# A change to a kernel

A Trainium2 kernel in Tile for eight cores. Each change is traced through the code before it is run; then its result is given, and at the end why.

## The inputs

From the reference program:

~~~python
D_MODEL = 1024
BATCH = 1
SEQ = 512
DEPTH = 2
HEAD_DIM = 64
GRID_W = 64
NA_HEADS = 4
NA_WIN_ROWS = 8
NA_WIN_COLS = 16
DIL_HEADS = 6
DIL_PATTERNS = ((128, 1), (512, 4), (2048, 16))
DIL_Q_BLOCK = 128
CONV_CH = 384
CONV_WIDTH = 31
ROPE_THETA = 10000.0
NORM_EPS = 1e-6
NEG_INF = -1e30
NA_W = NA_HEADS * HEAD_DIM
DIL_W = DIL_HEADS * HEAD_DIM
D_MIX = NA_W + DIL_W + CONV_CH
D_IN = 4 * NA_W + 4 * DIL_W + 3 * CONV_CH
kernel_name = "hybrid_na_dilated_conformer_block"
_drawn_inputs = setup_float32
def setup_float32(seed: int = 0) -> dict:
    key = jax.random.key(0)
    ks = jax.random.split(key, 13)
    f32 = jnp.float32
    x = jax.random.normal(ks[0], (BATCH, SEQ, D_MODEL), f32)
    norm_g = 1.0 + 0.01 * jax.random.normal(ks[1], (DEPTH, D_MODEL), f32)
    w_in = jax.random.normal(ks[2], (DEPTH, D_MODEL, D_IN), f32) * D_MODEL ** -0.5
    na_rpb = 0.02 * jax.random.normal(ks[3], (DEPTH, NA_HEADS, 2 * NA_WIN_ROWS - 1, 2 * NA_WIN_COLS - 1), f32)
    conv_w = jax.random.normal(ks[4], (DEPTH, CONV_WIDTH, CONV_CH), f32) * CONV_WIDTH ** -0.5
    conv_b = 0.01 * jax.random.normal(ks[5], (DEPTH, CONV_CH), f32)
    conv_ln_g = 1.0 + 0.01 * jax.random.normal(ks[6], (DEPTH, CONV_CH), f32)
    conv_ln_b = 0.01 * jax.random.normal(ks[7], (DEPTH, CONV_CH), f32)
    pw_w = jax.random.normal(ks[8], (DEPTH, CONV_CH, CONV_CH), f32) * CONV_CH ** -0.5
    pw_b = 0.01 * jax.random.normal(ks[9], (DEPTH, CONV_CH), f32)
    w_out = jax.random.normal(ks[10], (DEPTH, D_MIX, D_MODEL), f32) * D_MIX ** -0.5
    final_g = 1.0 + 0.01 * jax.random.normal(ks[11], (D_MODEL,), f32)
    return {"x": x, "norm_g": norm_g, "w_in": w_in, "na_rpb": na_rpb, "conv_w": conv_w,
            "conv_b": conv_b, "conv_ln_g": conv_ln_g, "conv_ln_b": conv_ln_b, "pw_w": pw_w,
            "pw_b": pw_b, "w_out": w_out, "final_g": final_g}
def setup_float32(seed=0):
    import zlib
    import numpy as np
    out = dict(_drawn_inputs(seed))
    spreads = {}
    factors = {'norm_g': 8.0,
     'na_rpb': 8.0,
     'conv_b': 8.0,
     'conv_ln_g': 8.0,
     'conv_ln_b': 8.0,
     'pw_b': 8.0,
     'final_g': 5.652}
    for name, (base, spread) in spreads.items():
        noise = np.random.default_rng([zlib.crc32(name.encode()), seed]).standard_normal(out[name].shape)
        drawn = base * np.exp(spread * noise) if base else spread * noise
        out[name] = __import__('jax').numpy.asarray(drawn.astype(out[name].dtype))
    for name, factor in factors.items():
        out[name] = (out[name] * factor).astype(out[name].dtype)
    return out
def setup_inputs():
    return {k: jnp.asarray(v).astype(jnp.bfloat16) for k, v in setup_float32(0).items()}
~~~

## The kernel

This version passes the check below.

~~~python
import numpy as np
import ml_dtypes
import concourse.bass as bass
from concourse import mybir
BF = mybir.dt.bfloat16
F32 = mybir.dt.float32
F32R = mybir.dt.float32r
HF = mybir.dt.float16
AF = mybir.ActivationFunctionType
ALU = mybir.AluOpType
AX = mybir.AxisListType
G8 = [list(range(8))]
NEG = -1e30
EPS = 1e-6
UNIT = float(np.log(2.0) / 53)
D, S, HD = 1024, 512, 64
TOK = 64
ORDER = ("""
ABa ABb ho QKa thb u2a QKb u2b bsh conv t2 t1 CG cv1:A cv2:A mix thg fp0 cga kf:A cgb qf fp1 Bt0
sendC S2 Bt1 SH S0 waitC qst S3 S1 A3 thsh qsm Z0 qsf A0 GK E3 A1 E0 cb R3 E1 R0 mu T3 ks1 T0 C3:A
Z1 cc A2 csq Z2 thf R1 Z3 E2 ks2 ss T1 vt:A ms R2 Ss pow C0:A V3 As C1:A V0 gs Es V1 T2 dg gsh rb
C2:A Rs res yn Ts yg V2 Cs:A yf tny Vs act sendY ysh pw sendS hb waitY yc out1 waitS yk4 out2 out3
""".split(), """
QKa ABa ho ABb SH thb CG qst u2b thsh u2a QKb thg gsh cgb GK t1 cga t2 mix ks2 conv kf:A ks1 qf thf
gs S0 cv1:A S1 cv2:A A0 S2 qsm Z0 sendC A2 qsf E0 Z1 A1 E2 S3 waitC res cb E1 Ss A3 mu Z2 cc E3 R1
Z3 As T1 csq vt:A R3 ss Es ms R2 T3 pow R0 C3:A T2 Rs T0 C2:A dg V3 C0:V C1:A rb Ts yn V2 Cs:A yg V1
V0 Vs tny yf ysh act sendY sendS pw hb waitY out1 yc waitS yk4 out2 out3
""".split())
TB = (0, 1, 2)
BANK = (
    dict(zab=0, zqk=1, cps=2, zcg=3, qmp=4, fp0=5, fp1=6, S2=0, zsh=1, S0=2, S3=3, S1=4, qsm=5,
         zv=6, zgk=5, mu=3, P3=2, P0=4, ss=3, P1=2, Ss=0, P2=3, rb=6, xo=4, Ps=0, pwp=2),
    dict(zqk=0, zab=1, zsh=2, zcg=3, zgk=4, qmp=5, cps=6, S0=1, S1=2, S2=3, qsm=0, zv=5, S3=4,
         xo=6, Ss=1, mu=0, P1=3, ss=2, P3=4, P2=0, P0=1, rb=5, Ps=2, pwp=4),
)
def input_shard_spec():
    every = ("core_a", "core_b", "hbm")
    return {
        "x": (None, every, None),
        "conv_w": (None, None, every),
    }
def _tables():
    bf = ml_dtypes.bfloat16
    ident = np.eye(128, dtype=np.float32)
    mix = np.zeros((128, 128), np.float32)
    for d in range(64):
        sw = (d + 32) % 64
        mix[d, d] = 1
        mix[64 + sw, d] = 1
        mix[sw, 64 + d] = 1
        mix[64 + d, 64 + d] = 1
    pair = np.zeros((128, 128), np.float32)
    for p in range(128):
        pair[p, p] = 1
        pair[p, (p + 64) % 128] = 1
    idb = np.zeros((128, 48), np.float32)
    for c in range(48):
        idb[c, c] = 1
        idb[64 + c, c] = 1
    flip = np.zeros((128, 128), np.float32)
    for q in range(64):
        flip[q, 63 - q] = 1
        flip[64 + q, 127 - q] = 1
    swap = np.zeros((128, 128), np.float32)
    for p in range(128):
        swap[p, 64 * (p // 64) + (p % 64 + 32) % 64] = 1
    consts = np.concatenate([ident, mix, pair, idb, flip, swap], axis=1).astype(bf)
    inv = 10000.0 ** (-np.arange(32, dtype=np.float64) * 2.0 / 64)
    ang = np.arange(S, dtype=np.float64)[None, :] * inv[:, None]
    rot = np.stack([np.concatenate([np.cos(ang)] * 2, 0),
                    np.concatenate([np.sin(ang), -np.sin(ang)], 0)], 1).astype(np.float32)
    p = np.arange(128)[:, None]
    u = np.arange(1024)[None, :]
    delta = u - p - 448
    m = ((np.abs(delta) <= 64).astype(int)
         + ((np.abs(delta) <= 256) & (delta % 4 == 0)).astype(int)
         + (delta % 16 == 0).astype(int))
    dil = np.array([7.6e31, 0.0, -53.0, -84.0])[m].astype(bf)
    c = np.arange(64)
    cs = np.clip(c - 8, 0, 48)
    j = np.arange(64)
    win = (j[None, :] >= cs[:, None]) & (j[None, :] < cs[:, None] + 16)
    na = np.tile(np.where(win, 0.0, 7.6e31), (2, 16)).astype(bf)
    cmt = np.stack([na] * 4 + [dil] * 4).reshape(1024, 1024)
    bst = np.stack([dil[:, 448 - 128 * (r % 4):960 - 128 * (r % 4)] for r in range(8)]).reshape(1024, S)
    sel = np.zeros((8, 128, 4), np.float32)
    sel[:4] = (0, 1, 0, -1)
    sel[4:] = (1, 0, 0, 0)
    return consts, rot, cmt, bst, sel.reshape(1024, 4)
def kernel(tc, ins, outs):
    nc = tc.nc
    pid = nc.partition_id()
    consts_np, rot_np, cm_np, bst_np, sel_np = _tables()
    consts_d = nc.inline_tensor(consts_np, name="consts_d")
    rot_d = nc.inline_tensor(rot_np, name="rot_d")
    cm_d = nc.inline_tensor(cm_np, name="cm_d")
    bst_d = nc.inline_tensor(bst_np, name="bst_d")
    sel_d = nc.inline_tensor(sel_np, name="sel_d")
    rpbs = nc.dram_tensor("rpbs", [2, 640], BF)
    out = outs[0][0]
    V, A, P_, T = nc.vector, nc.scalar, nc.gpsimd, nc.tensor
    sbp = tc.sbuf_pool(name="sb", bufs=1)
    wkp = tc.sbuf_pool(name="wk", bufs=1)
    psp = tc.psum_pool(name="ps", bufs=1)
    with sbp as sb, wkp as wk, psp as ps, tc.manual_schedule():
        def psum(b, name="pz"):
            return ps.tile([128, S], F32, name=name, tag=f"b{b}", bufs=1)
        x_own = sb.tile([64, D], BF, name="x_own")
        nc.sync.dma_start(x_own[:], ins["x"][0])
        cst = sb.tile([128, 688], BF, name="cst")
        nc.sync.dma_start(cst[:], consts_d[:])
        ident, mix, pair, idb = cst[:, 0:128], cst[:, 128:256], cst[:, 256:384], cst[:, 384:432]
        flip = cst[:, 432:560]
        rts = sb.tile([64, 2, S], F32, name="rts")
        nc.sync.dma_start(rts[:], rot_d[:])
        gT = sb.tile([128, 2, 8], BF, name="gT")
        with nc.allow_non_contiguous_dma(reason="small vectors"):
            nc.sync.dma_start(gT[:], ins["norm_g"].rearrange("l (p m) -> p l m", p=128))
        sel = sb.tile([128, 4], F32, name="sel")
        wd = [sb.tile([31, 48], BF, name=f"wd{l}") for l in range(2)]
        nc.sync.dma_start(wd[0][:], ins["conv_w"][0])
        W = []
        for l in range(2):
            W.append(dict(
                qk=sb.tile([128, 8, 128], BF, name=f"wqk{l}"),
                gk=sb.tile([128, 8, 128], BF, name=f"wgk{l}"),
                v=sb.tile([128, 8, 128], BF, name=f"wv{l}"),
                sh=sb.tile([128, 8, 128], BF, name=f"wsh{l}"),
                ab=sb.tile([128, 8, 112], BF, name=f"wab{l}"),
                cg=sb.tile([128, 8, 64], BF, name=f"wcg{l}"),
                wo=sb.tile([128, 8, D], BF, name=f"wo{l}"),
                pw=sb.tile([128, 3, 384], BF, name=f"wpw{l}"),
            ))
            P_.memset(W[l]["ab"][:, :, 48:64], 0.0)
            P_.memset(W[l]["cg"][:, :, 48:64], 0.0)
        hi = pid // 4
        blk = pid % 4
        def fullcol(jj):
            return bass.ds(pid * 64 + hi * (768 + 128 * jj) + 256 * jj, 64)
        def shcol(jj):
            return bass.ds(hi * 64 + (1024 + 256 + 384 * jj), 64)
        def load(l, *names, eng=nc.sync):
            wi = ins["w_in"][l].rearrange("(p m) c -> p m c", p=128)
            w = W[l]
            wo = ins["w_out"][l]
            for n in names:
                cols = dict(qk=(fullcol(0), fullcol(1)), gk=(fullcol(3), shcol(1)), v=(fullcol(2), shcol(2)),
                            sh=(shcol(0), shcol(3))).get(n)
                if cols:
                    eng.dma_start(w[n][:, :, 0:64], wi[:, :, cols[0]])
                    eng.dma_start(w[n][:, :, 64:128], wi[:, :, cols[1]])
                elif n == "ab":
                    nc.sync.dma_start(w["ab"][:, :, 0:48], wi[:, :, bass.ds(pid * 48 + 2560, 48)])
                    nc.sync.dma_start(w["ab"][:, :, 64:112], wi[:, :, bass.ds(pid * 48 + 2944, 48)])
                elif n == "cg":
                    nc.sync.dma_start(w["cg"][:, :, 0:48], wi[:, :, bass.ds(pid * 48 + 3328, 48)])
                elif n == "pw":
                    nc.sync.dma_start(w["pw"][:], ins["pw_w"][l].rearrange("(p j) n -> p j n", p=128))
                elif n == "wo1":
                    nc.sync.dma_start(w["wo"][:, 4, :], wo[512:640, :])
                    nc.sync.dma_start(w["wo"][:, 5:8, :], wo[640:1024, :].rearrange("(p j) d -> p j d", p=128))
                elif n == "wo2":
                    nc.sync.dma_start(w["wo"][:, 0:4, :], wo[0:512, :].rearrange("(p k) d -> p k d", p=128))
                elif n == "rg":
                    src = rpbs[l:l + 1, :]
                    ap = bass.AP(tensor=src.tensor, offset=src.offset + 80 - 79, ap=[[1, 64], [31, 17], [1, 64]])
                    nc.sync.dma_start(rg[l][:], ap)
                elif n == "prm":
                    with nc.allow_non_contiguous_dma(reason="small vectors"):
                        for i, nm in enumerate(("conv_b", "conv_ln_g", "conv_ln_b", "pw_b")):
                            nc.sync.dma_start(prm_b[:, :, i, :], ins[nm].rearrange("l (p j) -> p l j", p=128))
                elif n == "cm":
                    nc.sync.dma_start(cm[:], cm_d[bass.ds(pid * 128, 128)])
                elif n == "bst":
                    nc.sync.dma_start(bst[:], bst_d[bass.ds(pid * 128, 128)])
                elif n == "fg":
                    for hh in range(2):
                        nc.sync.dma_start(fgb[64 * hh:64 * hh + 64, :],
                                          ins["final_g"][512 * hh:512 * hh + 512].unsqueeze(0).to_broadcast([64, 512]))
                elif n == "sel":
                    nc.sync.dma_start(sel[:], sel_d[bass.ds(pid * 128, 128)])
                elif n == "wd1":
                    nc.sync.dma_start(wd[1][:], ins["conv_w"][1])
                else:
                    raise KeyError(n)
        zpad = sb.tile([2, 2, 80], BF, name="zpad")
        prm_b = sb.tile([128, 2, 4, 3], BF, name="prm_b")
        prm = sb.tile([128, 2, 4, 3], F32, name="prm")
        rt = sb.tile([128, 2, S], F32, name="rt")
        rtq = sb.tile([64, 2, 128], F32, name="rtq")
        cm = sb.tile([128, 1024], BF, name="cm")
        bst = sb.tile([128, S], BF, name="bst")
        bsh = sb.tile([128, S], F32, name="bsh")
        rg = [sb.tile([64, 17, 64], BF, name=f"rg{l}") for l in range(2)]
        Bt = [sb.tile([128, 1024], F32, name=f"Bt{l}") for l in range(2)]
        fgb = sb.tile([128, S], BF, name="fgb")
        gate = sb.tile([1, 8], HF, name="gate")
        gate_d = nc.dram_tensor("gate_d", [1, 8], HF)
        ngate = [0]
        def hold(src):
            g = ngate[0]
            ngate[0] += 1
            P_.tensor_copy(gate[:, g:g + 1], src)
            nc.sync.dma_start(gate_d[:, g:g + 1], gate[:, g:g + 1])
        V.memset(zpad[:], 0.0)
        onesh = sb.tile([128, 128], HF, name="onesh")
        V.memset(onesh[:], 1.0)
        onesw = sb.tile([128, S], HF, name="onesw")
        V.memset(onesw[:], 1.0)
        load(0, "qk")
        load(0, "ab", "sel")
        mhalf = sb.tile([128, 1], F32, name="mhalf")
        V.memset(mhalf[:], -0.5)
        ones = sb.tile([128, 128], BF, name="ones")
        V.memset(ones[:], 1.0)
        onesf = sb.tile([64, 128], F32, name="onesf")
        V.memset(onesf[:], 1.0)
        u2 = [sb.tile([112, 272], HF, name=f"u2{l}") for l in range(2)]
        wqt = [sb.tile([128, 2, 16], BF, name=f"wqt{l}") for l in range(2)]
        Wc = [sb.tile([112, 16, 112], BF, name=f"wc{l}") for l in range(2)]
        for l in range(2):
            V.memset(u2[l][:], 0.0)
            V.memset(wqt[l][:], 0.0)
            V.memset(Wc[l][:, :, 48:64], 0.0)
        def warm_up(n):
            if not n:
                return
            warm = psum(6)
            for i in range(n):
                T.matmul(warm[:], onesh[:], onesw[:], start=True, stop=True)
        warm_up(9)
        xs = wk.tile([64, 4], F32, name="xs")
        xsq = wk.tile([64, D], BF, name="xsq")
        A.activation(xsq[:, 0:512], x_own[:, 0:512], AF.Square, accum_out=xs[:, 0:1])
        V.tensor_tensor_reduce(xsq[:, 512:1024], x_own[:, 512:1024], x_own[:, 512:1024], 1.0, 0.0,
                               ALU.mult, ALU.add, xs[:, 1:2])
        V.tensor_tensor(xs[:, 2:3], xs[:, 0:1], xs[:, 1:2], ALU.add)
        V.tensor_scalar(xs[:, 2:3], xs[:, 2:3], 1.0 / D, EPS, ALU.mult, ALU.add)
        P_.tensor_tensor(xs[:, 3:4], xs[:, 2:3], mhalf[0:64, :], ALU.pow)
        P_.dma_start(bass.AP(tensor=rpbs.tensor if hasattr(rpbs, "tensor") else rpbs, offset=0,
                            ap=[[640, 2], [545, 2], [1, 80]]), zpad[:])
        P_.dma_start(rpbs[:, 80:545],
                    ins["na_rpb"].rearrange("l h a b -> l h (a b)")[:, bass.ds(blk, 1), :]
                    .rearrange("l h n -> l (h n)"))
        gTf = sb.tile([128, 2, 8], F32, name="gTf")
        V.tensor_copy(gTf[:], gT[:])
        identf = sb.tile([64, 64], F32, name="identf")
        V.tensor_copy(identf[:], ident[0:64, 0:64])
        identr = sb.tile([128, 128], F32R, name="identr")
        V.tensor_copy(identr[:], ident)
        identh = sb.tile([128, 128], HF, name="identh")
        A.copy(identh[:], ident)
        mixr = sb.tile([128, 128], F32R, name="mixr")
        A.copy(mixr[:], mix)
        swapr = sb.tile([128, 128], F32R, name="swapr")
        A.copy(swapr[:], cst[:, 560:688])
        dgh = wk.tile([64, 64], BF, name="dgh")
        V.tensor_scalar(dgh[:], ident[0:64, 0:64], xs[:, 3:4], None, ALU.mult)
        dgl = wk.tile([64, 64], BF, name="dgl")
        V.scalar_tensor_tensor(dgl[:], ident[0:64, 0:64], xs[:, 3:4], dgh[:], ALU.mult, ALU.subtract)
        xn = psum("o")[:].rearrange("p (m t) -> p m t", m=8)
        for m in range(8):
            T.matmul(xn[:, m, :], x_own[:, m::8], dgh[:], start=True, stop=False)
            T.matmul(xn[:, m, :], x_own[:, m::8], dgl[:], start=False, stop=True)
        halves = [slice(0, 4), slice(4, 8)]
        def gather_h(l, mine):
            h = sb.tile([128, 8, 8, 64], HF, name=f"h{l}")
            with tc.collective(replica_groups=G8, shared_outs=[h[:]], sems=2) as cc:
                for i, ms_ in enumerate(halves):
                    cc.remote_dma_broadcast_einops(h[:, ms_], mine[:, ms_], remote_sem=cc.sems[i],
                                                   repeat="R p m t -> S p m R t")
                hold(mine[0:1, 4, 0:1])
                for i, ms_ in enumerate(halves):
                    cc.wait_inc(cc.sems[i], 16, acquire=[h[:, ms_]])
            return h
        flips = sb.tile([64, 64], BF, name="flips")
        def build_wc(l):
            wtp = psum(5)
            T.matmul(wtp[0:48, 0:31], wd[l][:], ident[0:31, 0:31], start=True, stop=True)
            wtp = wtp[0:48]
            q = wqt[l]
            V.tensor_scalar(q[0:48, 0, :], wtp[:, 0:31:2], 0.5, None, ALU.mult)
            V.tensor_scalar(q[64:112, 0, 0:15], wtp[:, 1:31:2], 0.5, None, ALU.mult)
            V.tensor_scalar(q[0:48, 1, 1:16], wtp[:, 1:31:2], 0.5, None, ALU.mult)
            V.tensor_scalar(q[64:112, 1, :], wtp[:, 0:31:2], 0.5, None, ALU.mult)
            for p in range(2):
                V.tensor_tensor(Wc[l][:, :, 64 * p:64 * p + 48],
                                               idb[0:112].unsqueeze(1).to_broadcast([112, 16, 48]),
                                               q[0:112, p, :].unsqueeze(2).to_broadcast([112, 16, 48]), ALU.mult)
        def bias_mm(l, hh, b):
            fp = psum(b, "fp")
            for half in range(2):
                r0 = 8 * hh + 1 - half
                T.matmul(fp[64 * half:64 * half + 64, :], flips[:],
                         rg[l][:, r0:r0 + 8, :].rearrange("p a b -> p (a b)"), start=True, stop=True)
            return fp
        def bias_add(l, hh, fp):
            c5 = slice(512 * hh, 512 * hh + 512)
            V.scalar_tensor_tensor(Bt[l][:, c5], cm[:, c5], UNIT, fp[:], ALU.mult, ALU.add)
        def sum_rows(src, b):
            ss = psum(b, "ss")
            for i, a in enumerate(src):
                T.matmul(ss[0:64, 0:1], a, ones[:, 0:1], start=(i == 0), stop=(i == len(src) - 1))
            return ss
        def rstd(ss, scale, ms):
            V.tensor_scalar(ms[:, 0:1], ss[0:64, 0:1], scale, EPS, ALU.mult, ALU.add)
        def rpow(ms):
            P_.tensor_tensor(ms[:, 1:2], ms[:, 0:1], mhalf[0:64, :], ALU.pow)
        def rdiag(ms):
            dg = wk.tile([64, 64], F32, name="dg")
            V.tensor_scalar(dg[:], identf[:], ms[:, 1:2], None, ALU.mult)
            return dg
        def rbcast(dg, b):
            rb = psum(b, "rb")
            T.matmul(rb[:, 0:64], onesf[:], dg[:], start=True, stop=True)
            return rb
        mine0 = wk.tile([128, 8, 64], HF, name="mine0")
        for ms_ in halves:
            V.tensor_tensor(mine0[:, ms_], xn[:, ms_], gTf[:, 0, ms_].unsqueeze(2).to_broadcast([128, 4, 64]), ALU.mult)
        h = gather_h(0, mine0)
        V.tensor_scalar(rt[0:64, 0, :], rts[:, 0, :], sel[0:64, 0:1], sel[0:64, 1:2], ALU.mult, ALU.add)
        A.activation(rt[64:128, 0, :], rts[:, 0, :], AF.Identity, scale=sel[0:64, 0:1], bias=sel[0:64, 1:2])
        V.tensor_scalar(rt[0:64, 1, :], rts[:, 1, :], sel[0:64, 0:1], None, ALU.mult)
        A.activation(rt[64:128, 1, :], rts[:, 1, :], AF.Copy, scale=sel[0:64, 0:1])
        V.tensor_scalar(flips[:], flip[0:64, 0:64], sel[0:64, 3:4], None, ALU.mult)
        warm_up(13)
        build_wc(0)
        load(0, "rg", "cm", "gk", "cg", "v", "sh", "bst", "wd1", "prm", "pw", "wo1", "wo2")
        for l in range(2):
            w = W[l]
            hf = h[:].rearrange("p m r t -> p m (r t)")
            def zmm(z, wt, ms_):
                for m in ms_:
                    T.matmul(z, wt[:, m, :], hf[:, m, :], start=(m == 0), stop=(m == 7))
            t1 = wk.tile([128, S], F32R, name="t1")
            t2 = wk.tile([128, S], F32R, name="t2")
            qf = wk.tile([64, S], F32R, name="qf")
            kf = wk.tile([64, S], F32R, name="kf")
            ho = wk.tile([128, 8, 128], HF, name="ho")
            thb = wk.tile([112, S], F32, name="thb")
            thg = wk.tile([128, 256], F32, name="thg")
            csrc = wk.tile([48, 8, 128], HF, name="csrc")
            crec = wk.tile([128, 3, 128], HF, name="crec")
            cb = wk.tile([128, 3, 64], HF, name="cb")
            ccn = wk.tile([128, 3, 64], F32, name="ccn")
            csq = wk.tile([128, 3, 64], BF, name="csq")
            yn = wk.tile([128, 3, 64], F32, name="yn")
            tny = wk.tile([128, 3, 64], F32, name="tny")
            act = wk.tile([128, 3, 64], HF, name="act")
            hb = wk.tile([128, 3, 64], F32, name="hb")
            yc = wk.tile([128, 3, 64], HF, name="yc")
            lms = wk.tile([64, 2], F32, name="lms")
            ks = wk.tile([128, S], F32R, name="ks")
            qst = wk.tile([128, 128], F32R, name="qst")
            qsf = wk.tile([128, 128], F32R, name="qsf")
            thf = wk.tile([64, S], F32, name="thf")
            gs = wk.tile([64, S], F32, name="gs")
            thsh = wk.tile([128, 128], F32, name="thsh")
            gsh = wk.tile([64, 128], F32, name="gsh")
            vt = wk.tile([128, 4, 128], HF, name="vt")
            yf = wk.tile([64, 8, 64], HF, name="yf")
            yr = wk.tile([128, 4, 64], HF, name="yr")
            ysh = wk.tile([64, 128], HF, name="ysh")
            yshr = wk.tile([64, 8, 128], HF, name="yshr")
            yk4 = wk.tile([128, 64], HF, name="yk4")
            o = psum("o")
            P = {}
            X = {}
            def bk(n):
                if n not in P:
                    P[n] = psum(BANK[l][n], n)
                return P[n]
            def cp(e, out_, in_):
                if e == "A":
                    A.copy(out_, in_)
                else:
                    V.tensor_copy(out_, in_)
            def gated(out_, th, z):
                V.scalar_tensor_tensor(out_, th, 1.0, z, ALU.add, ALU.mult)
            def lnb(i):
                return prm[:, l, i, :].unsqueeze(2).to_broadcast([128, 3, 64])
            def st_Z(t):
                for m in range(8):
                    T.matmul(bk("zv")[:, 128 * t:128 * t + 128], hf[:, m, 128 * t:128 * t + 128], w["v"][:, m, :],
                             start=(m == 0), stop=(m == 7))
            def st_CG():
                for m in range(8):
                    for hh in range(2):
                        T.matmul(bk("zcg")[64 * hh:64 * hh + 64, 0:256], w["cg"][:, m, :],
                                 hf[:, m, 256 * hh:256 * hh + 256], start=(m == 0), stop=(m == 7))
            def st_cg(hh):
                rows = slice(64 * hh, 64 * hh + 48)
                gated(csrc[:, 4 * hh:4 * hh + 4, 64:128], thg[rows, :].rearrange("p (s t) -> p s t", t=64),
                      bk("zcg")[rows, 0:256].rearrange("p (s t) -> p s t", t=64))
            def st_conv():
                for jj in range(16):
                    T.matmul(bk("cps")[0:112, 0:256], Wc[l][:, jj, :], u2[l][:, jj:jj + 256],
                             start=(jj == 0), stop=(jj == 15))
            def st_cv(e, ph):
                cp(e, csrc[:, :, ph:64:2], bk("cps")[64 * ph:64 * ph + 48, 0:256].rearrange("p (s t) -> p s t", t=32))
            def st_SH():
                for m in range(8):
                    T.matmul(bk("zsh")[:, 0:128], w["sh"][:, m, :], ho[:, m, :], start=(m == 0), stop=(m == 7))
            def st_mix():
                T.matmul(bk("qmp")[:], identr[:], t1[:], start=True, stop=False)
                T.matmul(bk("qmp")[:], swapr[:], t2[:], start=False, stop=True)
            def st_qst():
                V.tensor_tensor(qst[0:64, :], bk("zsh")[0:64, 0:128], rtq[:, 0, :], ALU.mult)
                V.tensor_tensor(qst[64:128, :], bk("zsh")[0:64, 0:128], rtq[:, 1, :], ALU.mult)
            def q_of(u):
                return qsf[:] if u == "s" else qf[:, 128 * int(u):128 * int(u) + 128]
            def st_S(u):
                T.matmul(bk("S" + u)[:], q_of(u), ks[:] if u == "s" else kf[:], start=True, stop=True)
            def st_A(u):
                bias = bsh[:] if u == "s" else Bt[l][:, 448 - 128 * int(u):960 - 128 * int(u)]
                X["sc" + u] = wk.tile([128, S], F32, name="sc", bufs=3)
                X["st" + u] = wk.tile([128, 4], F32, name="st", bufs=6)
                V.tensor_tensor_reduce(X["sc" + u][:], bk("S" + u)[:], bias, 1.0, 3e38, ALU.add, ALU.min,
                                       X["st" + u][:, 1:2])
            def st_E(u):
                st = X["st" + u]
                X["pr" + u] = wk.tile([128, S], HF, name="pr", bufs=5)
                A.activation(X["pr" + u][:], X["sc" + u][:], AF.Exp, bias=st[:, 1:2], scale=-1.0, accum_out=st[:, 2:3])
            def st_R(u):
                st = X["st" + u]
                V.reciprocal(st[:, 3:4], st[:, 2:3])
                X["dg" + u] = wk.tile([128, 128], HF, name="dgn", bufs=5)
                V.tensor_scalar(X["dg" + u][:], identh[:], st[:, 3:4], 0.5, ALU.mult, ALU.mult)
            def st_T(u):
                for t in range(4):
                    T.matmul(bk("P" + u)[:, 128 * t:128 * t + 128], X["pr" + u][:, 128 * t:128 * t + 128],
                             X["dg" + u][:], start=True, stop=True)
            def st_C(e, u):
                X["pT" + u] = wk.tile([128, S], HF, name="pT", bufs=5)
                cp(e, X["pT" + u][:], bk("P" + u)[:])
            def st_V(u):
                v0 = 64 if u == "s" else 0
                oT = o[64:128, 0:128] if u == "s" else o[0:64, 128 * int(u):128 * int(u) + 128]
                for t in range(4):
                    T.matmul(oT, vt[:, t, v0:v0 + 64], X["pT" + u][:, 128 * t:128 * t + 128],
                             start=(t == 0), stop=(t == 3))
            def st_sendC():
                X["cc"] = cc = tc.collective(replica_groups=G8, shared_outs=[crec[:]], sems=1)
                X["c"] = cc = cc.__enter__()
                cc.remote_dma_broadcast_einops(
                    crec[:], csrc[:],
                    remote_sem=cc.sems[0], rearrange="R (i j) S f -> S (R i) j f", sizes={"i": 16, "j": 3})
                if l == 0:
                    hold(csrc[0:1, 0, 0:1])
                    load(1, "rg", "qk", "ab", "gk")
                    P_.tensor_copy(prm[:], prm_b[:])
            def st_waitC():
                X["c"].wait_inc(X["c"].sems[0], 16, acquire=[crec[:]])
                X["cc"].__exit__(None, None, None)
            def st_sendY():
                X["cc"] = cc = tc.collective(replica_groups=G8, shared_outs=[yr[:], yshr[:]], sems=2)
                X["c"] = cc = cc.__enter__()
                cc.remote_dma_broadcast_einops(
                    yr[:], yf[:],
                    remote_sem=cc.sems[0], rearrange="R (i k) S t -> S (R i) k t", sizes={"i": 16, "k": 4})
            def st_sendS():
                cc = X["c"]
                cc.remote_dma_broadcast_einops(yshr[:], ysh[:], remote_sem=cc.sems[1], repeat="R p t -> S p R t")
                if l == 0:
                    hold(ysh[0:1, 0:1])
                    load(1, "cg", "v", "sh")
            def st_waitY():
                X["c"].wait_inc(X["c"].sems[0], 16, acquire=[yr[:]])
            def st_waitS():
                X["c"].wait_inc(X["c"].sems[1], 16, acquire=[yshr[:]])
                X["cc"].__exit__(None, None, None)
            def st_yk4():
                yfl = yshr[:].rearrange("p r t -> p (r t)")
                P_.tensor_copy(yk4[0:64, :], yfl[:, bass.ds(pid * 64, 64)])
                P_.tensor_copy(yk4[64:128, :], yfl[:, bass.ds(pid * 64 + 512, 64)])
            def st_mu():
                for jj in range(3):
                    T.matmul(bk("mu")[:, 0:64], onesh[:], cb[:, jj, :], start=(jj == 0), stop=(jj == 2))
            def st_pw():
                for jo in range(3):
                    for jj in range(3):
                        T.matmul(bk("pwp")[:, 64 * jo:64 * jo + 64], w["pw"][:, jj, jo::3], act[:, jj, :],
                                 start=(jj == 0), stop=(jj == 2))
            def st_yg():
                for jj in range(3):
                    V.tensor_scalar(yn[:, jj, :], yn[:, jj, :], prm[:, l, 1, jj:jj + 1], prm[:, l, 2, jj:jj + 1],
                                    ALU.mult, ALU.add)
            def st_hb():
                for jj in range(3):
                    V.tensor_scalar(hb[:, jj, :], bk("pwp")[:, 64 * jj:64 * jj + 64], 0.5, prm[:, l, 3, jj:jj + 1],
                                    ALU.mult, ALU.add)
            def st_res():
                xo = bk("xo")
                if l == 0:
                    for m in range(8):
                        T.matmul(xo[:, 64 * m:64 * m + 64], x_own[:, m::8], ident[0:64, 0:64], start=m == 0,
                                 stop=False, skip_group_check=True)
                else:
                    for hh in range(2):
                        rows = slice(64 * hh, 64 * hh + 64)
                        first = True
                        for xx in (xhi, xlo):
                            for m in range(8):
                                T.matmul(xo[rows, m::8], xx[:, m, :], ident[:, rows], start=first, stop=False,
                                         skip_group_check=True)
                                first = False
            def st_bsh():
                P_.tensor_copy(rtq[:], rts[:, :, bass.ds(blk * 128, 128)])
                P_.tensor_scalar(bsh[:], bst[:], UNIT, None, ALU.mult)
            def yt(k):
                return yr[:, k, :] if k < 4 else yk4[:] if k == 4 else yc[:, k - 5, :]
            def st_out(ks_):
                xo = bk("xo")
                if l == 0:
                    for m in range(8):
                        for k in ks_:
                            T.matmul(xo[:, 64 * m:64 * m + 64], w["wo"][:, k, m::8], yt(k), start=False,
                                     stop=k == 7, skip_group_check=True)
                else:
                    for k in ks_:
                        for hh in range(2):
                            rows = slice(64 * hh, 64 * hh + 64)
                            T.matmul(xo[rows, :], yt(k), w["wo"][:, k, 512 * hh:512 * hh + 512], start=False,
                                     stop=(k == 7), skip_group_check=True)
            steps = dict(
                QKa=lambda: zmm(bk("zqk")[:], w["qk"], range(4)), QKb=lambda: zmm(bk("zqk")[:], w["qk"], range(4, 8)),
                ABa=lambda: zmm(bk("zab")[0:112], w["ab"], range(4)),
                ABb=lambda: zmm(bk("zab")[0:112], w["ab"], range(4, 8)),
                GK=lambda: zmm(bk("zgk")[:], w["gk"], range(8)), CG=st_CG, SH=st_SH, mix=st_mix, conv=st_conv,
                t1=lambda: V.tensor_tensor(t1[:], bk("zqk")[:], rt[:, 0, :], ALU.mult),
                t2=lambda: V.tensor_tensor(t2[:], bk("zqk")[:], rt[:, 1, :], ALU.mult),
                ho=lambda: P_.tensor_copy(ho[:], hf[:, :, bass.ds(blk * 128, 128)]),
                qf=lambda: A.activation(qf[:], bk("qmp")[0:64, :], AF.Copy, scale=-0.125),
                kf=lambda e: cp(e, kf[:], bk("qmp")[64:128, :]),
                thb=lambda: A.activation(thb[64:112, :], bk("zab")[64:112, :], AF.Tanh, scale=0.5),
                u2a=lambda: gated(u2[l][0:48, 8:264], thb[64:112, 1::2], bk("zab")[0:48, 1::2]),
                u2b=lambda: gated(u2[l][64:112, 7:263], thb[64:112, 0::2], bk("zab")[0:48, 0::2]),
                thg=lambda: A.activation(thg[:], bk("zcg")[:, 0:256], AF.Tanh, scale=0.5),
                cga=lambda: st_cg(0), cgb=lambda: st_cg(1),
                cv1=lambda e: st_cv(e, 0), cv2=lambda e: st_cv(e, 1),
                qst=st_qst,
                qsm=lambda: T.matmul(bk("qsm")[:, 0:128], mixr[:], qst[:], start=True, stop=True),
                qsf=lambda: A.activation(qsf[:], bk("qsm")[:, 0:128], AF.Copy, scale=-0.125),
                thsh=lambda: A.activation(thsh[64:128, :], bk("zsh")[64:128, 0:128], AF.Tanh, scale=0.5),
                gsh=lambda: gated(gsh[:], thsh[64:128, :], bk("zsh")[64:128, 0:128]),
                ks1=lambda: V.tensor_tensor(ks[0:64, :], bk("zgk")[64:128, :], rts[:, 0, :], ALU.mult),
                ks2=lambda: V.tensor_tensor(ks[64:128, :], bk("zgk")[64:128, :], rts[:, 1, :], ALU.mult),
                thf=lambda: A.activation(thf[:], bk("zgk")[0:64, :], AF.Tanh, scale=0.5),
                gs=lambda: gated(gs[:], thf[:], bk("zgk")[0:64, :]),
                vt=lambda e: cp(e, vt[:].rearrange("p t c -> p (t c)"), bk("zv")[:]),
                sendC=st_sendC, waitC=st_waitC, sendY=st_sendY, sendS=st_sendS, waitY=st_waitY, waitS=st_waitS,
                yk4=st_yk4, res=st_res, bsh=st_bsh,
                cb=lambda: V.tensor_tensor(cb[:], crec[:, :, 0:64], lnb(0), ALU.add),
                mu=st_mu,
                cc=lambda: V.scalar_tensor_tensor(ccn[:], bk("mu")[:, 0:64].unsqueeze(1).to_broadcast([128, 3, 64]),
                                                  -1.0 / 384, cb[:], ALU.mult, ALU.add),
                csq=lambda: A.activation(csq[:], ccn[:], AF.Square),
                ss=lambda: P.update(ss=sum_rows([csq[:, jj, :] for jj in range(3)], BANK[l]["ss"])),
                ms=lambda: rstd(P["ss"], 1.0 / 384, lms), pow=lambda: rpow(lms),
                dg=lambda: X.update(dg=rdiag(lms)),
                rb=lambda: P.update(rb=rbcast(X["dg"], BANK[l]["rb"])),
                yn=lambda: V.tensor_tensor(yn[:], ccn[:], P["rb"][:, 0:64].unsqueeze(1).to_broadcast([128, 3, 64]),
                                           ALU.mult),
                yg=st_yg,
                tny=lambda: A.activation(tny[:], yn[:], AF.Tanh, scale=0.5),
                act=lambda: gated(act[:], tny[:], yn[:]), pw=st_pw, hb=st_hb,
                yc=lambda: V.scalar_tensor_tensor(yc[:], hb[:], 0.5, crec[:, :, 64:128], ALU.mult, ALU.mult),
                yf=lambda: V.tensor_tensor(yf[:].rearrange("p s t -> p (s t)"), o[0:64, :], gs[:], ALU.mult),
                ysh=lambda: V.tensor_tensor(ysh[:], o[64:128, 0:128], gsh[:], ALU.mult),
                out1=lambda: st_out(range(4)), out2=lambda: st_out((4,)), out3=lambda: st_out((5, 6, 7)),
            )
            for hh in range(2):
                steps[f"fp{hh}"] = lambda hh=hh: P.update({f"fp{hh}": bias_mm(l, hh, BANK[l][f"fp{hh}"])})
                steps[f"Bt{hh}"] = lambda hh=hh: bias_add(l, hh, P[f"fp{hh}"])
            for t in range(4):
                steps[f"Z{t}"] = lambda t=t: st_Z(t)
            for u in "0123s":
                for f, n in ((st_S, "S"), (st_A, "A"), (st_E, "E"), (st_R, "R"), (st_T, "T"), (st_V, "V")):
                    steps[n + u] = lambda f=f, u=u: f(u)
                steps["C" + u] = lambda e, u=u: st_C(e, u)
            for name in ORDER[l]:
                n, _, e = name.partition(":")
                if e:
                    steps[n](e)
                else:
                    steps[n]()
            xo = P["xo"]
            if l == 0:
                x1 = xo[:].rearrange("p (m t) -> p m t", m=8)
                for hh in range(2):
                    P[f"fp{hh}"] = bias_mm(1, hh, TB[hh])
                sq = wk.tile([128, 8, 64], BF, name="sq")
                for ms_ in halves:
                    A.activation(sq[:, ms_], x1[:, ms_], AF.Square)
                xg = wk.tile([128, 8, 64], F32, name="xg")
                V.tensor_tensor(xg[:], x1, gTf[:, 1, :].unsqueeze(2).to_broadcast([128, 8, 64]), ALU.mult)
                xms = wk.tile([64, 2], F32, name="xms")
                ss = sum_rows([sq[:, m, :] for m in range(8)], TB[2])
                rstd(ss, 1.0 / D, xms)
                rpow(xms)
                bias_add(1, 0, P["fp0"])
                warm_up(5)
                rb = rbcast(rdiag(xms), TB[2])
                mine1 = wk.tile([128, 8, 64], HF, name="mine1")
                for ms_ in halves:
                    V.tensor_tensor(mine1[:, ms_], xg[:, ms_], rb[:, 0:64].unsqueeze(1).to_broadcast([128, 4, 64]), ALU.mult)
                h = gather_h(1, mine1)
                xhi = sb.tile([128, 8, 64], BF, name="xhi")
                A.copy(xhi[:], x1)
                xlo = sb.tile([128, 8, 64], BF, name="xlo")
                V.tensor_tensor(xlo[:], x1, xhi[:], ALU.subtract)
                bias_add(1, 1, P["fp1"])
                load(1, "pw", "wo1", "wo2", "fg")
                build_wc(1)
                warm_up(12)
            else:
                fsq = wk.tile([128, S], BF, name="fsq")
                fst = wk.tile([128, 4], F32, name="fst")
                A.activation(fsq[:], xo[:], AF.Square, accum_out=fst[:, 0:1])
                fsb = wk.tile([128, 2], BF, name="fsb")
                V.tensor_copy(fsb[:, 0:1], fst[:, 0:1])
                V.tensor_tensor(fsb[:, 1:2], fst[:, 0:1], fsb[:, 0:1], ALU.subtract)
                fss = psum(TB[2], "fss")
                T.matmul(fss[:, 0:1], pair, fsb[:, 0:1], start=True, stop=False)
                T.matmul(fss[:, 0:1], pair, fsb[:, 1:2], start=False, stop=True)
                V.tensor_scalar(fst[:, 1:2], fss[:, 0:1], 1.0 / D, EPS, ALU.mult, ALU.add)
                P_.tensor_tensor(fst[:, 2:3], fst[:, 1:2], mhalf[:, 0:1], ALU.pow)
                fo = wk.tile([128, S], BF, name="fo")
                V.scalar_tensor_tensor(fo[:], xo[:], fst[:, 2:3], fgb[:], ALU.mult, ALU.mult)
                fall = sb.tile([128, 8, S], BF, name="fall")
                with tc.collective(replica_groups=G8, shared_outs=[fall[:]], sems=1) as cc:
                    cc.remote_dma_broadcast_einops(fall[:], fo[:], remote_sem=cc.sems[0], repeat="R p f -> S p R f")
                    cc.wait_inc(cc.sems[0], 16, acquire=[fall[:]])
                for hh in range(2):
                    eng = nc.sync if hh else nc.scalar
                    eng.dma_start(out[:, 512 * hh:512 * hh + 512].rearrange("(r t) f -> t r f", r=8),
                                  fall[64 * hh:64 * hh + 64])
~~~

## The check

Each version is built for the chip and then run in the instruction-level simulator with its race detector on. The run must end, and the outputs must be finite and agree with the reference within bounds. A version can fail by a data race, a semaphore race, a deadlock, NaN or inf, wrong values, a read of memory that it has not written, or a refusal by the build. The simulator fills memory that was never written with NaN and refuses most reads of bytes that still belong to an earlier tile. Tile gives a tile its slot at its first write; tiles of one tag take their slots in the order in which the code first writes them, while other ready work may be reordered; a deadlock over slots is found when the kernel is built. The race detector takes semaphore waits and drains, with what follows from them, as order. Queue order serves between TensorE's matmuls and transposes, except in the row-tile case below; on another engine it does not order a compute instruction's write after an earlier compute instruction's read, whatever the distance. It also counts as data races, when nothing orders them, two engines on one PSUM bank and 32-partition quadrant, reads included; two matmuls from different row tiles of one tiling mode into one bank and quadrant; and two Pool instructions in which different Q7 cores both read or both write the same 16 partitions, the cores being counted from each operand's start partition. A wait on an engine's compute instruction covers its earlier compute instructions. Most reads of SBUF or PSUM bytes last written under another tensor's name are refused, padding included.

## Change 1, to the kernel above

~~~diff
--- before.py
+++ after.py
@@ -16,22 +16,23 @@
 D, S, HD = 1024, 512, 64
 TOK = 64
 ORDER = ("""
-ABa ABb ho QKa thb u2a QKb u2b bsh conv t2 t1 CG cv1:A cv2:A mix thg fp0 cga kf:A cgb qf fp1 Bt0
-sendC S2 Bt1 SH S0 waitC qst S3 S1 A3 thsh qsm Z0 qsf A0 GK E3 A1 E0 cb R3 E1 R0 mu T3 ks1 T0 C3:A
-Z1 cc A2 csq Z2 thf R1 Z3 E2 ks2 ss T1 vt:A ms R2 Ss pow C0:A V3 As C1:A V0 gs Es V1 T2 dg gsh rb
-C2:A Rs res yn Ts yg V2 Cs:A yf tny Vs act sendY ysh pw sendS hb waitY yc out1 waitS yk4 out2 out3
+ABa ABb ho QKa thb u2b QKb u2a conv t1 t2 CG cv1:A cv2:A mix thg fp0 cga kf:A cgb SH qf Bt0 sendC
+fp1 thsh bsh S0 qst S3 Bt1 S1 S2 Z0 A0 waitC Z1 A2 E0 Z2 A1 E2 Z3 A3 qsm E1 GK R2 R0 qsf E3 R1 cb
+vt:A gsh R3 mu T2 ks1 T0 C2:A T3 ks2 T1 C0:A cc Ss C1:V csq res thf As ss V1 C3:A V0 ms gs Es pow V3
+V2 dg Rs rb yf Ts yn Cs:A sendY yg Vs tny ysh act sendS waitY pw out1 hb waitS yk4 yc out2 out3a
+out3b
 """.split(), """
-QKa ABa ho ABb SH thb CG qst u2b thsh u2a QKb thg gsh cgb GK t1 cga t2 mix ks2 conv kf:A ks1 qf thf
-gs S0 cv1:A S1 cv2:A A0 S2 qsm Z0 sendC A2 qsf E0 Z1 A1 E2 S3 waitC res cb E1 Ss A3 mu Z2 cc E3 R1
-Z3 As T1 csq vt:A R3 ss Es ms R2 T3 pow R0 C3:A T2 Rs T0 C2:A dg V3 C0:V C1:A rb Ts yn V2 Cs:A yg V1
-V0 Vs tny yf ysh act sendY sendS pw hb waitY out1 yc waitS yk4 out2 out3
+ABa QKa ho QKb GK t2 t1 ABb thf gs mix thb ks1 SH qf u2a CG thsh u2b kf:A qst gsh conv ks2 thg cga
+cgb S1 cv2:A S3 cv1:A A1 S0 S2 sendC A0 qsm Z0 E1 A2 Z1 qsf waitC Z2 A3 E2 Ss cb E0 As mu Z3 E3 cc
+res R1 R2 csq T1 Es R3 ss T2 R0 T3 vt:A ms Rs T0 pow C3:A Ts C0:A dg V3 C1:V C2:A rb V0 Cs:A yn V2
+yg V1 Vs yf tny ysh act sendY sendS pw waitY hb out1 waitS yk4 yc out2 out3
 """.split())
-TB = (0, 1, 2)
+TB = (0, 1, 4)
 BANK = (
-    dict(zab=0, zqk=1, cps=2, zcg=3, qmp=4, fp0=5, fp1=6, S2=0, zsh=1, S0=2, S3=3, S1=4, qsm=5,
-         zv=6, zgk=5, mu=3, P3=2, P0=4, ss=3, P1=2, Ss=0, P2=3, rb=6, xo=4, Ps=0, pwp=2),
-    dict(zqk=0, zab=1, zsh=2, zcg=3, zgk=4, qmp=5, cps=6, S0=1, S1=2, S2=3, qsm=0, zv=5, S3=4,
-         xo=6, Ss=1, mu=0, P1=3, ss=2, P3=4, P2=0, P0=1, rb=5, Ps=2, pwp=4),
+    dict(zab=0, zqk=1, cps=2, zcg=3, qmp=4, fp0=5, zsh=6, fp1=0, S0=1, S3=2, S1=3, S2=4, zv=5,
+         qsm=0, zgk=1, mu=4, P2=3, P0=2, P3=0, P1=6, Ss=5, xoA=3, xoB=2, ss=4, rb=6, Ps=5, pwp=4),
+    dict(zab=0, zqk=1, zgk=2, qmp=3, zsh=4, zcg=5, cps=6, S1=1, S3=0, S0=3, S2=4, qsm=2, zv=5,
+         Ss=6, mu=1, xo=3, P1=2, ss=4, P2=0, P3=6, P0=1, Ps=4, rb=5, pwp=6),
 )
 def input_shard_spec():
     every = ("core_a", "core_b", "hbm")
@@ -207,8 +208,12 @@
         V.memset(onesh[:], 1.0)
         onesw = sb.tile([128, S], HF, name="onesw")
         V.memset(onesw[:], 1.0)
-        load(0, "qk")
-        load(0, "ab", "sel")
+        nc.sync.dma_start(bass.AP(tensor=rpbs.tensor if hasattr(rpbs, "tensor") else rpbs, offset=0,
+                            ap=[[640, 2], [545, 2], [1, 80]]), zpad[:])
+        load(0, "qk", "ab", "sel")
+        nc.sync.dma_start(rpbs[:, 80:545],
+                    ins["na_rpb"].rearrange("l h a b -> l h (a b)")[:, bass.ds(blk, 1), :]
+                    .rearrange("l h n -> l (h n)"))
         mhalf = sb.tile([128, 1], F32, name="mhalf")
         V.memset(mhalf[:], -0.5)
         ones = sb.tile([128, 128], BF, name="ones")
@@ -228,7 +233,7 @@
             warm = psum(6)
             for i in range(n):
                 T.matmul(warm[:], onesh[:], onesw[:], start=True, stop=True)
-        warm_up(9)
+        warm_up(8)
         xs = wk.tile([64, 4], F32, name="xs")
         xsq = wk.tile([64, D], BF, name="xsq")
         A.activation(xsq[:, 0:512], x_own[:, 0:512], AF.Square, accum_out=xs[:, 0:1])
@@ -237,11 +242,6 @@
         V.tensor_tensor(xs[:, 2:3], xs[:, 0:1], xs[:, 1:2], ALU.add)
         V.tensor_scalar(xs[:, 2:3], xs[:, 2:3], 1.0 / D, EPS, ALU.mult, ALU.add)
         P_.tensor_tensor(xs[:, 3:4], xs[:, 2:3], mhalf[0:64, :], ALU.pow)
-        P_.dma_start(bass.AP(tensor=rpbs.tensor if hasattr(rpbs, "tensor") else rpbs, offset=0,
-                            ap=[[640, 2], [545, 2], [1, 80]]), zpad[:])
-        P_.dma_start(rpbs[:, 80:545],
-                    ins["na_rpb"].rearrange("l h a b -> l h (a b)")[:, bass.ds(blk, 1), :]
-                    .rearrange("l h n -> l (h n)"))
         gTf = sb.tile([128, 2, 8], F32, name="gTf")
         V.tensor_copy(gTf[:], gT[:])
         identf = sb.tile([64, 64], F32, name="identf")
@@ -325,7 +325,7 @@
         V.tensor_scalar(flips[:], flip[0:64, 0:64], sel[0:64, 3:4], None, ALU.mult)
         warm_up(13)
         build_wc(0)
-        load(0, "rg", "cm", "gk", "cg", "v", "sh", "bst", "wd1", "prm", "pw", "wo1", "wo2")
+        load(0, "rg", "cm", "gk", "cg", "v", "sh", "bst", "wd1", "prm", "pw")
         for l in range(2):
             w = W[l]
             hf = h[:].rearrange("p m r t -> p m (r t)")
@@ -447,6 +447,7 @@
                     remote_sem=cc.sems[0], rearrange="R (i j) S f -> S (R i) j f", sizes={"i": 16, "j": 3})
                 if l == 0:
                     hold(csrc[0:1, 0, 0:1])
+                    load(0, "wo1", "wo2")
                     load(1, "rg", "qk", "ab", "gk")
                     P_.tensor_copy(prm[:], prm_b[:])
             def st_waitC():
@@ -490,12 +491,12 @@
                     V.tensor_scalar(hb[:, jj, :], bk("pwp")[:, 64 * jj:64 * jj + 64], 0.5, prm[:, l, 3, jj:jj + 1],
                                     ALU.mult, ALU.add)
             def st_res():
-                xo = bk("xo")
                 if l == 0:
                     for m in range(8):
-                        T.matmul(xo[:, 64 * m:64 * m + 64], x_own[:, m::8], ident[0:64, 0:64], start=m == 0,
+                        T.matmul(xo_of(m), x_own[:, m::8], ident[0:64, 0:64], start=m % 4 == 0,
                                  stop=False, skip_group_check=True)
                 else:
+                    xo = bk('xo')
                     for hh in range(2):
                         rows = slice(64 * hh, 64 * hh + 64)
                         first = True
@@ -509,14 +510,16 @@
                 P_.tensor_scalar(bsh[:], bst[:], UNIT, None, ALU.mult)
             def yt(k):
                 return yr[:, k, :] if k < 4 else yk4[:] if k == 4 else yc[:, k - 5, :]
-            def st_out(ks_):
-                xo = bk("xo")
+            def xo_of(m):
+                return bk("xoA" if m < 4 else "xoB")[:, 64 * (m % 4):64 * (m % 4) + 64]
+            def st_out(ks_, ms=range(8)):
                 if l == 0:
-                    for m in range(8):
+                    for m in ms:
                         for k in ks_:
-                            T.matmul(xo[:, 64 * m:64 * m + 64], w["wo"][:, k, m::8], yt(k), start=False,
+                            T.matmul(xo_of(m), w["wo"][:, k, m::8], yt(k), start=False,
                                      stop=k == 7, skip_group_check=True)
                 else:
+                    xo = bk('xo')
                     for k in ks_:
                         for hh in range(2):
                             rows = slice(64 * hh, 64 * hh + 64)
@@ -568,6 +571,7 @@
                 yf=lambda: V.tensor_tensor(yf[:].rearrange("p s t -> p (s t)"), o[0:64, :], gs[:], ALU.mult),
                 ysh=lambda: V.tensor_tensor(ysh[:], o[64:128, 0:128], gsh[:], ALU.mult),
                 out1=lambda: st_out(range(4)), out2=lambda: st_out((4,)), out3=lambda: st_out((5, 6, 7)),
+                out3a=lambda: st_out((5, 6, 7), range(4)), out3b=lambda: st_out((5, 6, 7), range(4, 8)),
             )
             for hh in range(2):
                 steps[f"fp{hh}"] = lambda hh=hh: P.update({f"fp{hh}": bias_mm(l, hh, BANK[l][f"fp{hh}"])})
@@ -584,16 +588,15 @@
                     steps[n](e)
                 else:
                     steps[n]()
-            xo = P["xo"]
             if l == 0:
-                x1 = xo[:].rearrange("p (m t) -> p m t", m=8)
+                x1 = [P[n][:, 0:256].rearrange("p (m t) -> p m t", m=4) for n in ("xoA", "xoB")]
                 for hh in range(2):
                     P[f"fp{hh}"] = bias_mm(1, hh, TB[hh])
                 sq = wk.tile([128, 8, 64], BF, name="sq")
-                for ms_ in halves:
-                    A.activation(sq[:, ms_], x1[:, ms_], AF.Square)
                 xg = wk.tile([128, 8, 64], F32, name="xg")
-                V.tensor_tensor(xg[:], x1, gTf[:, 1, :].unsqueeze(2).to_broadcast([128, 8, 64]), ALU.mult)
+                for ms_, x in zip(halves, x1):
+                    A.activation(sq[:, ms_], x, AF.Square)
+                    V.tensor_tensor(xg[:, ms_], x, gTf[:, 1, ms_].unsqueeze(2).to_broadcast([128, 4, 64]), ALU.mult)
                 xms = wk.tile([64, 2], F32, name="xms")
                 ss = sum_rows([sq[:, m, :] for m in range(8)], TB[2])
                 rstd(ss, 1.0 / D, xms)
@@ -606,14 +609,17 @@
                     V.tensor_tensor(mine1[:, ms_], xg[:, ms_], rb[:, 0:64].unsqueeze(1).to_broadcast([128, 4, 64]), ALU.mult)
                 h = gather_h(1, mine1)
                 xhi = sb.tile([128, 8, 64], BF, name="xhi")
-                A.copy(xhi[:], x1)
+                for ms_, x in zip(halves, x1):
+                    A.copy(xhi[:, ms_], x)
                 xlo = sb.tile([128, 8, 64], BF, name="xlo")
-                V.tensor_tensor(xlo[:], x1, xhi[:], ALU.subtract)
+                for ms_, x in zip(halves, x1):
+                    V.tensor_tensor(xlo[:, ms_], x, xhi[:, ms_], ALU.subtract)
                 bias_add(1, 1, P["fp1"])
                 load(1, "pw", "wo1", "wo2", "fg")
                 build_wc(1)
                 warm_up(12)
             else:
+                xo = P["xo"]
                 fsq = wk.tile([128, S], BF, name="fsq")
                 fst = wk.tile([128, 4], F32, name="fst")
                 A.activation(fsq[:], xo[:], AF.Square, accum_out=fst[:, 0:1])
~~~

### Trace

1. Hunks in order.
 - `ORDER`: both step lists are rewritten; layer 0 gets `out3a out3b`.
 - `TB`: third entry 2 becomes 4. `BANK`: banks reassigned; layer 0 `xo` becomes `xoA=3`, `xoB=2`.
 - The two `rpbs` DMAs move from `P_` to `nc.sync`, around `load(0, "qk", "ab", "sel")`.
 - `warm_up(9)` becomes `warm_up(8)`, bank 6.
 - `wo1`, `wo2` of layer 0 move into `st_sendC` after `hold`.
 - `st_res`, `st_out`, new `xo_of`: layer 0 residual split over two banks, 256 columns each.
 - Tail: `x1` becomes two views; `sq`, `xg`, `xhi`, `xlo` work by halves; `xo = P["xo"]` moves to layer 1.

2. Are all steps still named once? Layer 0 has S, A, E, R, T, C and V for 0..3 and s, Z0..Z3, GK, both ks, thf, gs, the conv chain and the sends and waits; out3 is replaced by out3a (m 0..3) and out3b (m 4..7), both defined in `steps`. Layer 1 keeps all of its old names, with `out3`. No step is lost.

3. Does any bank tile get its first write before the previous tile's last access? Layer 0, with positions in the list:
 - b0: zab 1, last read u2a 8; fp1 25, Bt1 31; qsm 45, qsf 50; P3 62, C3 75.
 - b1: zqk 4, t2 11; S0 28, A0 35; zgk 47, gs 78.
 - b2: cps 9, cv2 14; S3 30, A3 44; P0 60, C0 65; xoB 70.
 - b3: zcg 12, cgb 20; S1 32, A1 41; P2 58, C2 61; xoA 70.
 - b4: qmp 15, qf 22; S2 33, A2 38; mu 57, cc 66; ss 73, ms 77; pwp 98, hb 100.
 - b5: wtp, fp0 17, Bt0 23; zv 34, vt 54; Ss 67, As 72; Ps 87, Cs 89.
 - b6: warm, zsh 21, gsh 55; P1 64, C1 68; rb 85, yn 88.
 Every interval ends before the next begins.

4. Tail and layer 1.
 - Tail: fp0 in b0 (after C3), fp1 in b1 (after gs), ss then rb in b4 (after hb); x1 stays in b3 and b2. None collide.
 - b0: zab 1, u2b 19; S3 30, A3 45; P2 63, C2 77.
 - b1: zqk 2, t1 7; S1 28, A1 32; mu 51, cc 54; P0 69, C0 73.
 - b2: xoB ends at `xlo`; zgk 5, ks2 24; qsm 37, qsf 42; P1 59, C1 76.
 - b3: qmp 11, kf 20; S0 33, A0 36; xo 55 to the end.
 - b4: zsh 14, gsh 22; S2 34, A2 40; ss 62, ms 67; Ps 72, Cs 80; then fss.
 - b5: zcg 17, cgb 27; zv 38, vt 66; rb 78, yn 81.
 - b6: cps 23, cv1 31; Ss 47, As 50; P3 65, C3 71; pwp 92, hb 94.
 All waits on slots point backwards in the code, so the banks give no cycle.

5. SBUF rings. `sc` has 3 slots. Layer 0 writes A0, A2, A1, then A3 at 44 after E0 at 39, and As at 72 after E2 at 42. Layer 1 writes A1, A0, A2, then A3 at 45 after E1 at 39, and As at 50 after E2 at 46. E2 needs only A2 at 40, and the earlier ScalarE steps E1 and qsf need nothing from As. `st` (6) and `pr`, `dgn`, `pT` (5) hold a layer's five tiles.

6. Producers before consumers? Layer 0: `rtq` and `bsh` come from bsh 27, read by qst 29 and As 72. Bt1 31 precedes A0 35, which reads columns 448:960 across both halves. cgb 20 and cv2 14 precede sendC 24; waitC 36 precedes cb 53. vt 54 precedes V1 74; ks2 63 and qsf 50 precede Ss 67; V2 82 and gs 78 precede yf 86; Cs 89 precedes Vs 92 and ysh 94. Each R precedes its T: R2 48/T2 58, R3 56/T3 62, Rs 84/Ts 87. Layer 1: u2b 19 before conv 23, cv1 31 before sendC 35, waitC 43 before cb 48, T0 69 after R0 64, V1 84 after C1 76, yc 98 before out3. No read of an unwritten tile appears.

7. Collectives: waitC closes `X["cc"]` before sendY reuses the key in both lists (36/90, 43/90); sendS and waitY lie between sendY and waitS. Each wait comes after its own send, so no core can wait ahead of its own contribution.

8. Split residual. m=0 and m=4 have `start=m % 4 == 0`, so each bank gets one clearing matmul. By the Trainium skill's PSUM page this clears the bits of the whole 2 KiB bank in the written quadrants; m=1..3 then find clear bits and overwrite, and later `start=False` matmuls add. Trips: m=0 goes to xoA 0:64, m=5 to xoB 64:128, m=7 to xoB 192:256. Readers take exactly 0:256, all written. Does a stray start hit b2 or b3 afterwards? P0 ended at 65 and P2 at 61; none follows before `xlo`.

9. Do ScalarE and VectorE collide on xoA? `sq` on ScalarE and `xg` on VectorE read one tile. Tile serializes two engines on one bank within a tensor, and its bank tracker covers reads. Shapes: `[128,4,64]` against `gTf[:, 1, ms_]` broadcast to `[128,4,64]`; `xhi[:, ms_]` and `xlo[:, ms_]` cover 0..3 and 4..7. Each VectorE instruction has one PSUM input. Closed.

10. `o` bank: yf (VectorE, rows 0:64) precedes Vs (TensorE, rows 64:128). Different quadrants, and one tensor tracked by Tile. V1, V0, V3, V2 are each complete groups in disjoint columns, so a `start` clearing the bank's bits loses no open sum.

11. Moved `rpbs` DMAs. `V.memset(zpad[:], 0.0)` precedes; `blk` is defined earlier. There is no cast or accumulate, and innermost runs are contiguous (80 and 465 elements), so HWDGE is allowed. The writes cover 0:80, 545:625 and 80:545 in each row; the `rg` read reaches 1+63+16*31+63 = 623, inside 625. Now writer and reader share the sync queue: is there a wait? The Trainium skill's DMA page says one queue does not order a DMA after an earlier write, so a semaphore is needed. Tile's access history must supply it; the read's hand-built AP carries `src.tensor`, the same DRAM tensor. The Tile pages promise all semaphores; the builder's handling is not printed. This remains the residual risk.

12. Could sync block itself? The zpad DMA waits only for an early memset. `hold(csrc...)` now precedes `wo1`, `wo2`; csrc needs w_in pieces and `conv_w`, all queued earlier, and `wo` is first read at out1 99. No cycle. On Pool, bsh now follows the gate copy and the prm copy, whose inputs were issued before sendC; qst merely waits for it.

13. Names: `xo_of` is a closure resolved at call time; layer 0 never touches `P["xo"]`, and layer 1 sets `xo` in `else`. `TB[2]=4` for fss comes after Ps ended at 80.

14. Weighing: bank lifetimes, rings, accumulation bits and producer order all close. The riskiest new access is the sync-queue `rpbs` write followed by the `rg` read, closed by Tile's dependency on the same `rpbs` tensor. A pass is expected.

Verdict before the run: it passes the check (chance of passing: 82 in 100).

### Result

The version passed the check.

## Why change 1 passed

A near version deadlocked:

~~~text
concourse.bass_interp.DeadlockException: Deadlock detected!
Tile xoB_609 (needed by I-610, InstMatmult from kernel.py::495) is waiting for a slot of tag 'b1' of pool 'ps' (bufs=1); all of that tag's slots are held by xoA_604.
If the tiles on a line above must be live at the same time, raise bufs= for their tag or give some of them another tag.
Core 0, ins I-611, InstMatmult from kernel.py::495 deadlocked waiting for instruction I-610, InstMatmult from kernel.py::495 to start in instruction I-611
Core 0, ins I-612, InstMatmult from kernel.py::495 deadlocked waiting for instruction I-610, InstMatmult from kernel.py::495 to start in instruction I-612
[cut]
~~~

From that version to this one:

~~~diff
--- before.py
+++ after.py
@@ -17,20 +17,21 @@
 TOK = 64
 ORDER = ("""
-ABa ABb ho QKa thb u2b QKb u2a conv t1 t2 CG cv2:A cv1:A mix thg fp0 cgb qf cga fp1 kf:A Bt0 sendC
-SH Bt1 S2 thsh S0 S1 A2 waitC S3 bsh Z0 A1 E2 Z1 A0 E1 GK R2 A3 E0 cb E3 R0 qst mu T0 ks2 qsm T2 qsf
-cc Z2 C0:A ks1 C2:A Z3 R3 csq Ss R1 vt:A ss As T3 thf V2 ms C3:A gsh V0 gs pow T1 Es V3 dg C1:A rb
-Rs yn V1 yg Ts res Cs:A yf tny Vs sendY act ysh pw sendS waitY hb out1 yc waitS yk4 out2 out3a out3b
+ABa ABb ho QKa thb u2b QKb u2a conv t1 t2 CG cv1:A cv2:A mix thg fp0 cga kf:A cgb SH qf Bt0 sendC
+fp1 thsh bsh S0 qst S3 Bt1 S1 S2 Z0 A0 waitC Z1 A2 E0 Z2 A1 E2 Z3 A3 qsm E1 GK R2 R0 qsf E3 R1 cb
+vt:A gsh R3 mu T2 ks1 T0 C2:A T3 ks2 T1 C0:A cc Ss C1:V csq res thf As ss V1 C3:A V0 ms gs Es pow V3
+V2 dg Rs rb yf Ts yn Cs:A sendY yg Vs tny ysh act sendS waitY pw out1 hb waitS yk4 yc out2 out3a
+out3b
 """.split(), """
-ABa QKa ho QKb GK t1 t2 ABb thf ks1 mix thb SH qf u2b CG kf:A qst u2a thsh gsh conv gs thg cga cgb
-ks2 S0 cv2:A S2 cv1:A A0 S3 S1 sendC A3 qsm Z0 qsf E0 A2 Z1 waitC E3 Z2 cb A1 Z3 E2 R3 mu Ss E1 cc
-T3 As res csq R0 Es ss R1 T0 ms R2 vt:A T1 pow Rs T2 C1:A C3:V Ts C0:A V1 dg Cs:V C2:A rb V0 yn V2
-yg V3 Vs yf tny ysh act sendY sendS pw waitY hb out1 waitS yk4 yc out2 out3
+ABa QKa ho QKb GK t2 t1 ABb thf gs mix thb ks1 SH qf u2a CG thsh u2b kf:A qst gsh conv ks2 thg cga
+cgb S1 cv2:A S3 cv1:A A1 S0 S2 sendC A0 qsm Z0 E1 A2 Z1 qsf waitC Z2 A3 E2 Ss cb E0 As mu Z3 E3 cc
+res R1 R2 csq T1 Es R3 ss T2 R0 T3 vt:A ms Rs T0 pow C3:A Ts C0:A dg V3 C1:V C2:A rb V0 Cs:A yn V2
+yg V1 Vs yf tny ysh act sendY sendS pw waitY hb out1 waitS yk4 yc out2 out3
 """.split())
-TB = (2, 3, 4)
+TB = (0, 1, 4)
 BANK = (
-    dict(zab=0, zqk=1, cps=2, zcg=3, qmp=4, fp0=5, fp1=6, zsh=0, S2=1, S0=2, S1=3, S3=4, zv=5,
-         zgk=6, mu=1, P0=3, qsm=2, P2=4, Ss=2, ss=1, P3=3, P1=4, rb=5, Ps=2, xoA=1, xoB=1, pwp=0),
-    dict(zab=0, zqk=1, zgk=2, qmp=3, zsh=4, zcg=5, cps=6, S0=1, S2=3, S3=0, S1=4, qsm=5, zv=2,
-         mu=6, Ss=1, P3=5, xo=0, ss=3, P0=4, P1=6, P2=1, Ps=3, rb=2, pwp=6),
+    dict(zab=0, zqk=1, cps=2, zcg=3, qmp=4, fp0=5, zsh=6, fp1=0, S0=1, S3=2, S1=3, S2=4, zv=5,
+         qsm=0, zgk=1, mu=4, P2=3, P0=2, P3=0, P1=6, Ss=5, xoA=3, xoB=2, ss=4, rb=6, Ps=5, pwp=4),
+    dict(zab=0, zqk=1, zgk=2, qmp=3, zsh=4, zcg=5, cps=6, S1=1, S3=0, S0=3, S2=4, qsm=2, zv=5,
+         Ss=6, mu=1, xo=3, P1=2, ss=4, P2=0, P3=6, P0=1, Ps=4, rb=5, pwp=6),
 )
 def input_shard_spec():
~~~

Splitting the layer 0 residual makes two accumulators live at once. `st_res` writes `xo_of(m)` for m=0..3 into `xoA`, then for m=4..7 into `xoB`. The `out1` to `out3b` matmuls add to both, and the tail reads both through `x1` until `xlo`.

Each `psum` tile has tag `b{b}` with `bufs=1`, so two such tiles need different bank numbers. The passing line is `xoA=3, xoB=2`. P2 leaves bank 3 at `C2:A`, and S3 and P0 leave bank 2 at A3 and `C0:A`, all before `res`. Nothing else takes either bank until after the tail.

The near version had `xoA=1, xoB=1`. Its message says `xoB_609`, needed by I-610, waits for tag `b1` held by `xoA_604`. I-610 is likely the m=4 matmul of `st_res`. `xoA` cannot be released, because its later readers and accumulating matmuls come after that matmul, so the wait never ends. The rule comes from the message: tiles that must be live together need different tags or more `bufs`. Tile finds this while building, so no program reaches a chip.

The trace in hindsight. The forecast was right. Step 3 decided it by giving `xoA` bank 3 and `xoB` bank 2, each free at `res`; step 8 showed one clearing `start` per bank. On recount, the list positions in steps 3 to 6 agree with the two lists, and the 623 of step 11 is right. Step 10 says that yf precedes Vs, which holds for layer 0 only (86 and 92): layer 1 has Vs at 85 and yf at 86, as the version before also had Vs first; its conclusion stands, since the two touch different quadrants of one tracked tensor. Step 14 ranks the `rpbs` access as riskiest, while the near version's failure shows that the pair of live accumulators was more delicate. Step 11 rested on Tile tracking the hand-built read, which was not printed; the pass settles that doubt for the simulator only. Step 7 is thin: `wait_inc` merely declares a count and holds no engine, so its place in the list is not where a core waits; the protection is that this core's later reads and writes of the acquired buffers wait for that count.

To carry over. When one PSUM accumulator is split into two tiles that stay live together, check that their tags differ under `bufs=1` and that each bank's earlier tile has its last read before the first write and no later tile enters until the last read.
